# A change to a kernel

A Trainium2 kernel in raw Bass. Each change is traced through the code before it is run; then its result is given, and at the end why.

## The inputs

From the reference program:

~~~python
D_MODEL = 1024
BATCH = 1
SEQ = 256
DEPTH = 1
DEC_BATCH = 8
DEC_SEQ = 8
PAST_LEN = 2048
PAGE_SIZE = 128
N_META = 16
D_MIX = D_MODEL
C_A = D_MIX // 2
HEAD_A = 64
H_A = C_A // HEAD_A
C_B = D_MIX - C_A
CONV_W = 31
D_DECAY_LORA = 64
D_AAA_LORA = 64
D_GATE_LORA = 128
SHIFT_COLS = 3 * C_A + D_DECAY_LORA + D_AAA_LORA + D_GATE_LORA
IN_COLS = SHIFT_COLS + 2 * C_B
N_EXPERTS = 32
TOP_K = 4
D_FF = D_MODEL
SWIGLU_LIMIT = 7.0
SWIGLU_ALPHA = 1.702
MOE_BLOCK = 128
RMS_EPS = 1e-5
LN_EPS = 1e-5
GN_EPS = 64e-5
kernel_name = "rwkv7_conformer_conv_moe_hybrid_step"
~~~

The reference program's inputs, by name, type and shape:

~~~text
x_prompt: float32 [1, 256, 1024]
x_sample: float32 [8, 8, 1024]
state_wkv: float32 [1, 8, 8, 64, 64]
state_shift: float32 [1, 8, 1792]
state_conv: float32 [1, 8, 30, 512]
meta_tokens: float32 [16, 1024]
norm_mix: float32 [1, 1024]
w_in: float32 [1, 1024, 2816]
tshift_mu: float32 [1, 1792]
decay_w0: float32 [1, 512]
decay_w2: float32 [1, 64, 512]
iclr_a0: float32 [1, 512]
iclr_a2: float32 [1, 64, 512]
gate_g2: float32 [1, 128, 512]
k_k: float32 [1, 512]
k_a: float32 [1, 512]
r_k: float32 [1, 8, 64]
lnx_w: float32 [1, 512]
lnx_b: float32 [1, 512]
glu_b: float32 [1, 1024]
dw_weight: float32 [1, 31, 512]
dw_bias: float32 [1, 512]
conv_ln_w: float32 [1, 512]
conv_ln_b: float32 [1, 512]
w_out: float32 [1, 1024, 1024]
norm_ffn: float32 [1, 1024]
w_router: float32 [1, 1024, 32]
b_router: float32 [1, 32]
w_gate: float32 [1, 32, 1024, 1024]
b_gate: float32 [1, 32, 1024]
w_up: float32 [1, 32, 1024, 1024]
b_up: float32 [1, 32, 1024]
w_down: float32 [1, 32, 1024, 1024]
b_down: float32 [1, 32, 1024]
norm_final: float32 [1024]
~~~

## The kernel

This version passes the check below. Parts that the changes do not touch are left out, as marked.

~~~python
from contextlib import ExitStack
import concourse.bass as bass
from concourse import mybir
ALU = mybir.AluOpType
ACT = mybir.ActivationFunctionType
AX = mybir.AxisListType
F32 = mybir.dt.float32
BF16 = mybir.dt.bfloat16
I32 = mybir.dt.int32
U32 = mybir.dt.uint32
P = 128
DM = 1024
# ... lines 13 to 15 left out
NSEQ, SL = 8, 8
NSA = NSEQ * SL
NT = NPR + NSA
TILES = [(0, 128), (128, 128), (256, NT - 256)]
CA, CB = 512, 512
NH, HD = 8, 64
NPAIR = NH // 2
# ... lines 23 to 35 left out
C = 64
# ... lines 37 to 44 left out
def build(nc, a):
    ctx = ExitStack()
    with ctx:
        stage_sems = []
        def sem(name):
            return ctx.enter_context(nc.semaphore(name))
# ... lines 51 to 57 left out
        bank = ctx.enter_context(nc.psum_tensor("bank", [P, 8, 512], F32))
        ring = ctx.enter_context(nc.sbuf_tensor("ring", [P, RING, UNIT], F32))
        arena_words = 36800
        arena = ctx.enter_context(nc.sbuf_tensor("arena", [P, arena_words], F32))
        cursor = [0]
        def shaped(v, *shape):
            if len(shape) == 2:
                return v.rearrange("p (a b) -> p a b", b=shape[1])
            if len(shape) == 3:
                return v.rearrange("p (a b c) -> p a b c", b=shape[1], c=shape[2])
            return v
# ... lines 69 to 83 left out
        ident = take(P)
# ... lines 85 to 87 left out
        identc = take(C)
# ... lines 89 to 108 left out
        mixer_start = cursor[0]
        rT, kT, vT, sqT, kkT, bT, gT, bonT, yT, zT = [take(4, NT) for _ in range(10)]
        zs = take(NSEQ * NPAIR, HD)
# ... lines 112 to 115 left out
        strictL, same16 = take(C), take(C)
        sel2 = take(2, 32)
        cursor[0] = mixer_start + 16832
        eL, emL, eLx = [take(4, NT) for _ in range(3)]
# ... lines 120 to 125 left out
        out_stored = sem("out_stored")
        stores = [0]
# ... lines 128 to 132 left out
        def load_unit(sp, t):
            if 4 <= t < UNITS_IN:
                sp.wait_ge(unit_used, t - 3)
            if t < UNITS_IN:
                n = IN_ORDER[t]
                src = a["w_in"][0].rearrange("(c p) n -> p c n", p=P)[:, :, n * 256:(n + 1) * 256]
                sp.dma_start(slot(t, 256), src).then_inc(unit_landed[slot_no(t)], 16)
            else:
                u = OUT_ORDER[t - UNITS_IN]
                src = a["w_out"][0].rearrange("(c p) n -> p c n", p=P)[:, 2 * u:2 * u + 2, :]
                sp.dma_start(slot(t, DM), src).then_inc(unit_landed[slot_no(t)], 16)
# ... lines 144 to 148 left out
            def link(ins):
                n[0] += 1
                ins.then_inc(s, 1)
                eng.wait_ge(s, n[0])
# ... lines 153 to 157 left out
        kept = take(2, NT)
# ... lines 159 to 172 left out
        s0c = shaped(flat(xt)[:, 0:NSEQ * NPAIR * HD], NSEQ * NPAIR, HD)
        kroot, rksum = usig[:, 0, :], usig[:, 1, :]
        vrow = shaped(flat(zs)[:, 0:384], 3, P)
        rdiag = shaped(flat(zs)[:, 384:768], 3, P)
        cbuf = shaped(flat(zT)[:, 0:1024], 2, CB)
        junk = [flat(v)[:, 0:DM] for v in (rT, kT, vT)]
        xkeep = [eL[:, c, :] if c < 4 else emL[:, c - 4, :] for c in range(KC)]
        ktmp = yT
        zsq = yT
# ... lines 182 to 188 stand in the diff
        icol, irow, ixor, itmp, rowm = [yi[:, P * i:P * i + P].bitcast(I32) for i in range(5)]
        geq = shaped(yi[:, 640:640 + 7 * C], 7, C)
        cgrp = yi[:, 1088:1088 + P].bitcast(I32)
        level = shaped(flat(sqT)[:, 0:2 * C], 2, C)
# ... lines 193 to 196 left out
        LDtok = shaped(ring_flat[:, 3 * UNIT + 4 * NSEG * EXTS:3 * UNIT + 4 * NSEG * EXTS + 3 * CA], 3, CA)
        def by_eight(ap):
            return ap.rearrange("p (s t) -> p s t", t=SL)
# ... lines 200 to 209 left out
        R = {n: lsem("mix_" + n) for n in names}
# ... lines 211 to 222 left out
        def lay_sides(copy, src, side):
            for i in range(2):
                rows, k = slice(64 * i, 64 * i + 64), side if i == 0 else 1 - side
# ... lines 226 to 229 left out
        def load_vectors(eng, first, last):
            for k in range(first, last):
                name, n = vectors[k]
                at = sum(m for _, m in vectors[:k])
                src = a[name][0]
                if name == "r_k":
                    src = src.rearrange("h k -> (h k)")
                eng.dma_start(vrow[at:at + n, 0, :], src.rearrange("(c p) -> c p", p=P)).then_inc(R["rows_in"], 16)
        with nc.Block() as block:
            @block.sync
            def _(sp):
# ... lines 241 to 270 left out
                sp.dma_start(a["conv_sample"][0][:, 0:HIST - SL, :],
                             a["state_conv"][0][:, SL:HIST, :]).then_inc(out_stored, 16)
# ... lines 273 to 277 left out
            stores[0] = 4 + NSEQ
            @block.gpsimd
            def _(pool):
                T = nc.gpsimd
                T.iota(icol, [[1, P]], base=0, channel_multiplier=0).then_inc(R["iota_done"], 1)
                T.iota(irow, [[0, P]], base=0, channel_multiplier=1).then_inc(R["iota_done"], 1)
                T.memset(small[:, :], 1.0).then_inc(R["small_set"], 1)
                T.memset(prev[:, :, 0:1], 0.0)
# ... lines 286 to 294 stand in the diff
                lay_sides(copied, kT, 1)
            @block.scalar
            def _(act):
# ... lines 298 to 317 left out
                A.copy(vecS[:, :], bank[:, 7, 2 * P:2 * P + NSEQ * NBA]).then_inc(R["vec_ready"], 1)
                act.wait_ge(R["vec_ready"], 1)
                def evacuate(n):
                    cb = order[n]
                    src = bank[:, n % 4, 0:NT]
# ... lines 323 to 386 left out
                def exps(j):
# ... lines 388 to 391 left out
                    A.activation(eL[:, j, :], li, ACT.Exp).then_inc(R["exp_ready"], 1)
# ... lines 393 to 424 left out
                for b in range(4):
                    act.wait_ge(R["s0_turned"], b + 1)
                    A.copy(zs[:, 8 * b:8 * b + 8, :], bank[:, 4 + b, :].rearrange("p (m v) -> p m v", v=HD))\
                        .then_inc(R["s0_read"], 1)
# ... lines 429 to 438 left out
            def _(pe):
# ... lines 440 to 447 left out
                M.transpose(bank[:, 7, 400:400 + KC], vrow[0:KC, 0, :], ident[0:KC, 0:KC]).then_inc(R["g_turned"], 1)
# ... lines 449 to 488 left out
                M.transpose(bank[:, 7, 2 * P:2 * P + NSEQ * NBA], vrow[0:NSEQ * NBA, 2, :],
                            ident[0:NSEQ * NBA, 0:NSEQ * NBA]).then_inc(R["rows_turned"], 1)
# ... lines 491 to 572 left out
                for b in range(4):
# ... lines 574 to 580 left out
                    mm.then_inc(R["s0_turned"], 1)
                project(20)
                pe.wait_ge(R["rk_ready"], 1)
                pe.wait_ge(R["s0_read"], 1)
                head_sums(rkT).then_inc(R["rk_added"], 1)
                def bonus_rows():
                    pe.wait_ge(R["rk_added_read"], 1)
                    pe.wait_ge(R["s0_read"], 4)
# ... lines 589 to 593 left out
            def _(dve):
# ... lines 595 to 619 left out
                V.tensor_tensor(rdiag, b2(ident, 3), b3(small[:, 12:15], P), ALU.mult).then_inc(R["rdiag_ready"], 1)
# ... lines 621 to 675 left out
                def conv_steps():
                    for k, (h, tap, r) in enumerate((h, tap, r) for h in range(2) for tap in range(CW) for r in range(2)):
                        j = 2 * h + r
                        w = vecW[:, 4 * tap + j:4 * tap + j + 1]
                        src = ext[:, j, :, tap:tap + SL]
# ... lines 681 to 685 left out
                        else:
                            dve.wait_ge(R["conv_step"], k - 1)
                            V.scalar_tensor_tensor(dst, src, w, dst, ALU.mult, ALU.add).then_inc(R["conv_step"], 1)
# ... lines 689 to 768 left out
                for j in range(4):
                    last = V.scalar_tensor_tensor(rkT[:, j, :], rT[:, j, :], vecA[:, V_RK + j:V_RK + j + 1],
# ... lines 771 to 781 left out
        def at_word(o, *shape, dt=F32):
            n = 1
            for d in shape:
                n *= d
            words = (n + 1) // 2 if dt == BF16 else n
            assert mixer_start + o + words <= arena_words
            v = arena[:, mixer_start + o:mixer_start + o + words]
            if dt != F32:
                v = v.bitcast(dt)
            return shaped(v, *shape)
        def in_ring(o, *shape):
            n = 1
            for d in shape:
                n *= d
            v = ring.rearrange("p s n -> p (s n)")[:, o:o + n]
            if len(shape) == 2:
                return shaped(v, *shape)
            return v.rearrange("p (a b c d) -> p a b c d", b=shape[1], c=shape[2], d=shape[3])
        def pair_tile(v):
            return v.rearrange("p (q j c) -> p q j c", q=2, j=NPAIR)
        def side_tile(v):
# ... lines 803 to 810 stand in the diff
        E = [pair_tile(at_word(o, 512)) for o in (4736, 23424)]
        A = [pair_tile(at_word(20864 + 512 * p, 512)) for p in range(NP3)]
        AT = [pair_tile(at_word(22400 + 512 * p, 512)) for p in range(2)]
        B16 = 17 * 16
        inv = at_word(10752, 2 * B16)
        low = at_word(11296, 2 * B16)
        invp = at_word(11840, 256)
        Acol = at_word(15488, 32, 16)
        ATcol = at_word(31104, 32, 16)
        Aall = at_word(20864, 24, 4, 16)
        ATall = at_word(22400, 16, 4, 16)
        Wc, Wc5 = [at_word(30080 + 256 * n, NPAIR, C) for n in range(2)]
        KBH = at_word(30592, NPAIR, 2, C)
        seq4 = at_word(31952, 4)
        zsg = at_word(1344, 4, NT)
        sout = at_word(2688, NPAIR, 512)
        RKq = arena[:, mixer_start:mixer_start + 8 * 4 * NT].rearrange("p (w x) -> p w x", w=2)
        def rkq(i, j, ts, n):
            return RKq[64 * i:64 * i + 64, :, j * NT + ts:j * NT + ts + n]
        names = ["v_turned", "vtok_ready", "hat_ready",
                 "last_turned", "last_copied", "z_scaled", "z_sig", "zT_ready",
                 "kb_turned", "kbtok_ready", "sc_done", "sc_read", "blk_done",
# ... lines 833 to 839 stand in the diff
            return 2 * (l - 4) + p + 1
        def inv_blocks(v, s):
            return v.rearrange("p (n x) -> p n x", x=34 * s)[:, :, 0:32 * s].rearrange("p n (r c) -> p n r c", c=16)
        def inv_rows(v):
            return v.rearrange("p (b x) -> p b x", b=2)[:, :, 0:256]
        def bank2(b):
            return bank[:, b, :].rearrange("p (q j c) -> p q j c", q=2, j=NPAIR)
        def bank1(b):
            return bank[:, b, 0:256].rearrange("p (j c) -> p j c", j=NPAIR)
        def bankw(b):
# ... lines 850 to 861 stand in the diff
                sp.dma_start(a["conv_sample"][0, s, HIST - SL:HIST, :],
                             csT[SL * s:SL * s + SL, :]).then_inc(out_stored, 16)
            sp.wait_ge(S["last_copied"], 1)
            sp.dma_start(a["shift_prompt"][0, 0].rearrange("(b p) -> b p", p=P),
                         lastT[0:NBA, :]).then_inc(out_stored, 16)
            sp.dma_start(a["shift_sample"][0].rearrange("s (b p) -> (s b) p", p=P),
                         lastT[NBA:NBA * (1 + NSEQ), :]).then_inc(out_stored, 16)
# ... lines 869 to 876 stand in the diff
            pool.wait_ge(S["inv_set"], 1)
            T.memset(inv.rearrange("p (n x) -> p n x", x=17)[:, :, 0:1], 1.0).then_inc(S["inv_set"], 1)
            T.tensor_tensor(bonT, bonT, vT, ALU.mult).then_inc(S["bon_ready"], 1)
            pool.wait_ge(S["bon_ready"], 1)
            for p in range(2):
                pool.wait_ge(S["sc_read"], 2 * p + 2)
                for q in range(2):
                    for i in range(2):
                        T.tensor_tensor(Nm[p][side(i), q], SC[side(i), 2 * p + q, :, i, 1, :],
                                        b2(identc[side(i)], NPAIR), ALU.subtract).then_inc(S["n_ready"], 1)
                        pool.wait_ge(S["n_ready"], 4 * p + 2 * q + i + 1)
        def scan_act(act):
            act.wait_ge(S["last_turned"], 1)
            nc.scalar.copy(lastT[0:NBA * (1 + NSEQ), :], bank[0:NBA * (1 + NSEQ), 7, 0:P]).then_inc(S["last_copied"], 1)
            for j in range(4):
                nc.scalar.activation(zsg[:, j, :], zT[:, j, :], ACT.Sigmoid, bias=vecA[:, V_CLB + j:V_CLB + j + 1],
                                     scale=vecA[:, V_CLW + j:V_CLW + j + 1]).then_inc(S["z_sig"], 1)
            for p in range(NP3):
# ... lines 895 to 924 stand in the diff
                    nc.scalar.copy(AT[p], bank2(AT_BANK[p])).then_inc(S["at_ready"], 1)
                act.wait_ge(S["a_done"], step(l, p))
                nc.scalar.copy(A[p], bank2(A_BANK[l][p])).then_inc(S["a_ready"], 1)
            level(4, 0)
            level(4, 1)
            level(5, 0)
            level(5, 1)
# ... lines 932 to 938 stand in the diff
                negated(c // 2, c % 2, 2).then_inc(S["un_ready"], 1)
                if c == 0:
                    act.wait_ge(S["y5_done"], 1)
                    nc.scalar.copy(yT[:, :, SM:NT], bank1(4)).then_inc(S["y5_read"], 1)
                act.wait_ge(S["y_done"], c + 1)
                nc.scalar.copy(yT[:, :, ts:ts + n], bank1(5)[:, :, 0:n]).then_inc(S["y_read"], 1)
        def scan_pe(pe):
            M = nc.tensor
            def scores(c):
                ts, n = CH[c], 32 if c == 4 else C
                for i in range(2):
                    for j in range(NPAIR):
                        mm = M.matmul(bankw(SC_BANK[c] + i)[:, j, :, 0:n], KBX[side(i), c, j, :, :].rearrange("p s c -> p (s c)"),
                                      rkq(i, j, ts, n), start=True, stop=True)
                mm.then_inc(S["sc_done"], 1)
            def turn_v(p):
                for q in range(2):
                    ts = CH[2 * p + q]
                    for j in range(NPAIR):
                        for i in range(2):
# ... lines 959 to 971 stand in the diff
                scores(c)
# ... lines 973 to 986 stand in the diff
                    at = 16 * (2 * (g % 2) + b)
                    i = g // 2
                    mm = M.matmul(bank[32 * g:32 * g + 32, 6, 0:384].rearrange("p (u c) -> p u c", c=16),
                                  sel2[32 * g:32 * g + 32, b, :],
# ... lines 991 to 1004 stand in the diff
                        mm = M.matmul(bankw(6)[side(i), j, :, SL * s:SL * s + SL],
                                      zs[side(i), NPAIR * s + j, :], rkq(i, j, SM + SL * s, SL),
# ... lines 1007 to 1041 stand in the diff
                        for i in range(2):
                            mm = M.matmul(bank2(b)[side(i), q, j, :], lhs[side(i), q, j, :],
                                          rhs[side(i), q, j, :], start=True, stop=True)
# ... lines 1045 to 1051 stand in the diff
                    pe.wait_ge(S["at_ready"], p + 1)
                square(G_BANK[p], Nm[p], AT[p]).then_inc(S["g_done"], 1)
# ... lines 1054 to 1062 stand in the diff
            def each(b, lhs, rhs, n_out, n_free, first, last):
                for j in range(NPAIR):
                    for i in range(2):
                        mm = M.matmul(bank1(b)[64 * i:64 * i + n_out, j, 0:n_free], lhs(i, j), rhs(i, j),
                                      start=(first and j == 0), stop=(last and j == NPAIR - 1))
                return mm
            def rows(v, i, n):
                return v[64 * i:64 * i + n]
            def identity(i, j):
                return ident[side(i), side(i)]
            def chunk(c):
                return c // 2, c % 2, SZ[c], CH[c]
            def own_w(c, b, last=False):
                p, q, n, ts = chunk(c)
                return each(b, lambda i, j: rows(SC, 1 - i, n)[:, c, j, i, 1, 0:n],
# ... lines 1078 to 1084 stand in the diff
                return each(b, lambda i, j: VU[p][:, i, q, j, :], lambda i, j: SC[:, c, j, i, 0, 0:n],
# ... lines 1086 to 1092 stand in the diff
            level_a(4, 1)
            pe.wait_ge(S["own_done"], 1)
            each(1, lambda i, j: szb[side(i), j, 1, :], identity, 64, C, False, True).then_inc(S["w5_done"], 1)
            level_g(5, 0)
            level_g(5, 1)
# ... lines 1098 to 1105 stand in the diff
                    pe.wait_ge(S["e_ready"], 4)
                    pe.wait_ge(S["un5_ready"], 2)
                else:
                    pe.wait_ge(S["sout_ready"], j)
# ... lines 1110 to 1117 stand in the diff
                if c:
                    pe.wait_ge(S["s_ready"], c)
                    pe.wait_ge(S["own_done"], c + 1)
                    each(c % 2, lambda i, j: kkT[side(i), j, ts:ts + n], lambda i, j: Zc[side(i), j, :],
                         n, C, False, True).then_inc(S["w_done"], 1)
                    if c == 1:
                        pe.wait_ge(S["y5_read"], 1)
                    each(3 + c % 2, identity, lambda i, j: Zc[side(i), j, :], 64, C, True, False)
# ... lines 1126 to 1130 left out
                if c < 4:
                    pe.wait_ge(S["a_ready"], 3 + p)
                if c == 0:
                    pe.wait_ge(S["a_ready"], 4)
# ... lines 1135 to 1143 left out
                if c == 0:
                    each(4, identity, lambda i, j: szb[side(i), j, 0, :], 64, C, True, False)
                    pe.wait_ge(S["un5_ready"], 2)
                    output_y(5, 4, False).then_inc(S["y5_done"], 1)
# ... lines 1148 to 1156 left out
        def scan_dve(dve):
# ... lines 1158 to 1160 left out
            for k in range(2):
                last = V.tensor_tensor(KBH[:, :, k].rearrange("p j (s t) -> p j s t", t=SL),
                                       KBX[:, 5, :, k].rearrange("p j (s t) -> p j s t", t=SL), g_end, ALU.mult)
            last.then_inc(S["hat_ready"], 1)
            def masked(c, w0, w1, n=C):
                dst = SC[:, c, :, :, w0:w1, 0:n].rearrange("p j i w c -> p i j w c")
                src = bank[:, SC_BANK[c]:SC_BANK[c] + 2, :].rearrange("p i (j w c) -> p i j w c", j=NPAIR, w=2)
                src = src[:, :, :, w0:w1, 0:n]
                m = msel[:, int(c == 5), w0:w1, 0:n]
                if w1 - w0 == 2:
                    dst = dst.rearrange("p i j w c -> p i j (w c)")
                    src = src.rearrange("p i j w c -> p (i j) (w c)")
                    m = m.rearrange("p w c -> p (w c)").unsqueeze(1).broadcast_to([P, 8, 2 * C])
                    dst, src, m = dst, src.rearrange("p (i j) c -> p i j c", i=2), \
                        m.rearrange("p (i j) c -> p i j c", i=2)
# ... lines 1176 to 1216 stand in the diff
                t = products(s, invp[:, 0:n * s * s].rearrange("p (n r c) -> p n r c", r=s, c=s),
# ... lines 1218 to 1230 stand in the diff
                                bank2(G_BANK[p]).rearrange("p q j c -> p (q j) c"),
                                b2(clow[:, l - 4, :], 8), ALU.mult).then_inc(S["e_ready"], 1)
            def z_affine(j):
# ... lines 1234 to 1241 stand in the diff
            V.tensor_copy(Wc5, bank1(1)).then_inc(S["wc5_ready"], 1)
            z_affine(0)
            level(5, 0)
            level(5, 1)
# ... lines 1246 to 1252 stand in the diff
                    dve.wait_ge(S["w_done"], c + 1)
# ... lines 1254 to 1261 stand in the diff
                dve.wait_ge(S["z_done"], c + 1)
                V.tensor_tensor(Zc, bank1(3 + c % 2), g_end, ALU.mult).then_inc(S["s_ready"], 1)
                if c < 4:
# ... lines 1265 to 1318 left out
        left = bit(3, NE)
# ... lines 1320 to 1346 left out
        PIECES = {PER - 3: 4, PER - 2: 2, PER - 1: 4}
# ... lines 1348 to 1369 left out
        def project_z(pe, d, first=4, last=8):
# ... lines 1371 to 1391 left out
        with nc.Block() as block:
            @block.sync
            def _(sp):
                scan_sp(sp)
                sp.wait_ge(S["old_done"], 4)
# ... lines 1397 to 1400 left out
                sp.dma_start(brow, a["b_router"].broadcast_to([P, NE])).then_inc(F["wr_in"], 16)
# ... lines 1402 to 1408 left out
                sp.dma_start(a["wkv_prompt"][0, 0].rearrange("(j h) v k -> (h v) j k", h=2), zpT)\
                    .then_inc(out_stored, 16)
# ... lines 1411 to 1440 left out
                for k in range(PER):
# ... lines 1442 to 1444 left out
                    else:
                        w = a["w_up" if k == PER - 3 else "w_down"][0][NE - 1].rearrange("(u p q) n -> u p q n", u=2, q=4)
                        rows = 4 // PIECES[k]
# ... lines 1448 to 1460 left out
                for i in range(3):
                    sp.wait_ge(F["fin_ready"], i + 1)
                    if i == 0:
                        sp.dma_start(a["y_prompt"][0, 0:P - META, :], fin[META:P, 0, :]).then_inc(out_stored, 16)
                    elif i == 1:
                        sp.dma_start(a["y_prompt"][0, P - META:2 * P - META, :], fin[:, 1, :])\
                            .then_inc(out_stored, 16)
# ... lines 1468 to 1474 stand in the diff
                T = nc.gpsimd
                pool.wait_ge(F["x_in"], 16)
                for d in range(KC):
                    pool.wait_ge(F["zp_ready"], d + 1)
                    T.tensor_tensor(x2T[:, d, :], x2T[:, d, :], xTk[:, d, :], ALU.add).then_inc(F["zx_ready"], 1)
# ... lines 1480 to 1482 left out
                pstep(T.tensor_copy(bpart[0], brq))
                pstep(T.tensor_tensor(brq, brq, bpart[0], ALU.subtract))
                pstep(T.tensor_copy(bpart[1], brq))
                pstep(T.tensor_tensor(brq, brq, bpart[1], ALU.subtract))
                T.tensor_copy(bpart[2], brq).then_inc(F["bias_split"], 1)
            @block.scalar
            def _(act):
                scan_act(act)
                A = nc.scalar
                act.wait_ge(out_stored, 16 * stores[0])
# ... lines 1493 to 1497 left out
                A.copy(zpT, bank[:, 3, 0:NPAIR * HD].rearrange("p (j k) -> p j k", j=NPAIR)).then_inc(F["zp_copied"], 1)
# ... lines 1499 to 1531 left out
                    act.wait_ge(F["gat_done"], n)
                    A.copy(xg, bank[:, 5, :]).then_inc(F["xg_ready"], 1)
                act.wait_ge(F["bias_split"], 1)
# ... lines 1535 to 1541 stand in the diff
                def sigmoid(at):
                    act.wait_ge(F["t1_ready"], at(1, 1))
                    A.activation(sg, t1, ACT.Sigmoid, scale=ALPHA).then_inc(F["sg_ready"], 1)
# ... lines 1545 to 1547 left out
                def take_down(at, skipped=0):
                    act.wait_ge(F["gcol_ready"], at(1, 1 - skipped))
                    act.wait_ge(unit_used, at(EU, UPRE + EU))
                    A.activation(y1, bank[:, 2, :], ACT.Identity, scale=gcol).then_inc(F["y1_ready"], 1)
# ... lines 1552 to 1595 left out
                def root(i, k):
                    n = TILES[i][1]
                    act.wait_ge(F["fin_sq"], k)
                    A.activation(small[0:n, 36 + i:37 + i], small[0:n, 40 + i:41 + i], ACT.Sqrt,
                                 bias=eps_fin[0:n, :], scale=1.0 / DM).then_inc(F["fin_root"], 1)
# ... lines 1601 to 1617 left out
                act.dma_start(a["y_prompt"][0, 2 * P - META:SEQ, :], fin[0:META, 2, :]).then_inc(out_stored, 16)
            @block.tensor
            def _(pe):
# ... lines 1621 to 1627 left out
                def head_rows(v, done):
                    for j in range(4):
                        M.matmul(bank[:, 4 + j, 0:NT], spread[32 * j:32 * j + 32, :], v[32 * j:32 * j + 32, :],
                                 start=True, stop=True).then_inc(F[done], 1)
                for d in range(1, KC):
                    if d > 1:
                        project_z(pe, d)
                    if d == 1:
# ... lines 1636 to 1642 left out
                        pe.wait_ge(S["y5_read"], 1)
                        pe.wait_ge(S["y_read"], 5)
                        head_sums(4, yT).then_inc(F["ysum_done"], 1)
                    if d == 2:
                        pe.wait_ge(S["sout_ready"], 4)
# ... lines 1648 to 1907 left out
            def _(dve):
# ... lines 1909 to 1911 left out
                dve.wait_ge(out_stored, 16 * stores[0])
# ... lines 1913 to 1922 left out
                for j in range(4):
                    last = V.scalar_tensor_tensor(bonT[:, j, :], bonT[:, j, :], vecA[:, V_LB + j:V_LB + j + 1],
# ... lines 1925 to 1957 left out
                for i in range(3):
                    last = V.scalar_tensor_tensor(logits[:, i, :], bank[:, 6, NE * i:NE * i + NE],
# ... lines 1960 to 1969 left out
                V.tensor_tensor(mask, left, logits, ALU.not_equal).then_inc(F["mask_ready"], 1)
                V.tensor_tensor(ex, logits, best[:, :, 0:1].broadcast_to([P, 3, NE]), ALU.subtract)\
# ... lines 1972 to 1978 left out
                last.then_inc(F["p_ready"], 1)
                V.tensor_copy(cnt, bank[:, 3, NE * 3:NE * 4])
# ... lines 1981 to 1987 stand in the diff
                                    gffn.rearrange("p (m h) -> p m h", h=2).unsqueeze(3).broadcast_to([P, 4, 2, C]),
                                    ALU.mult).then_inc(F["x_ready"], 1)
                take_x(1)
                dve.wait_ge(F["ex_ready"], 1)
                for i in range(3):
                    last = V.tensor_tensor_reduce(out=ex[:, i, :], in0=ex[:, i, :], in1=mask[:, i, :], scale=1.0,
# ... lines 1994 to 2010 left out
                def make_table():
# ... lines 2012 to 2015 left out
                    src, dst = incA, incB
                    for d in (1, 2, 4, 8, 16):
                        V.tensor_copy(dst[:, 0:d], src[:, 0:d])
                        link(V.tensor_tensor(dst[:, d:NE], src[:, d:NE], src[:, 0:NE - d], ALU.add))
                        src, dst = dst, src
# ... lines 2021 to 2069 left out
                def split_rows(at, skipped=0):
# ... lines 2071 to 2074 left out
                    V.tensor_tensor(y3, yr, y2, ALU.subtract).then_inc(F["y3_ready"], 1)
# ... lines 2076 to 2133 left out
                def scale(i, k, rows=None):
# ... lines 2135 to 2137 left out
                    if rows is None:
                        rows = acc[0:n, i, :].rearrange("p (h d) -> p h d", h=2)
# ... lines 2140 to 2180 left out
~~~

## The check

Each version is built for the chip and then run in the instruction-level simulator with its race detector on. The run must end, and the outputs must be finite and agree with the reference within bounds. A version can fail by a data race, a semaphore race, a deadlock, NaN or inf, wrong values, a read of memory that it has not written, or a refusal by the build. The simulator fills memory that was never written with NaN and refuses most reads of bytes that still belong to an earlier tile. The race detector takes semaphore waits and drains, with what follows from them, as order. Queue order serves between TensorE's matmuls and transposes, except in the row-tile case below; on another engine it does not order a compute instruction's write after an earlier compute instruction's read, whatever the distance. It also counts as data races, when nothing orders them, two engines on one PSUM bank and 32-partition quadrant, reads included; two matmuls from different row tiles of one tiling mode into one bank and quadrant; and two Pool instructions in which different Q7 cores both read or both write the same 16 partitions, the cores being counted from each operand's start partition. A wait on an engine's compute instruction covers its earlier compute instructions. Most reads of SBUF or PSUM bytes last written under another tensor's name are refused, padding included.

## Change 1, to the kernel above

~~~diff
--- before.py
+++ after.py
@@ -182,7 +182,7 @@
         CH, SZ = [0, 64, 128, 192, 256, NPR], [64, 64, 64, 64, 16, 64]
         SM = CH[5]
         KBX = flat(xt).rearrange("p (x j s c) -> p x j s c", x=6, j=4, s=2)
-        diagG = arena[:, mixer_start + 18176:mixer_start + 20224].rearrange("p (j s k) -> p j s k", j=4, s=NSEQ)
+        zsg_old = arena[:, mixer_start + 18176:mixer_start + 20224].rearrange("p (j s r v) -> p j s r v", j=4, s=4, r=2)
         zvar = arena[:, mixer_start + 31616:mixer_start + 31616 + NT]
         rkT = sqT
         yi = flat(yT)
@@ -286,9 +286,12 @@
                 T.memset(uf[:, :, 0:HIST], 0.0).then_inc(R["pads_set"], 1)
                 pool.wait_ge(R["rk_ready"], 1)
                 link = chain(pool, R["pool_step"])
-                link(T.tensor_tensor(diagG, identc.unsqueeze(1).unsqueeze(1).broadcast_to([P, 4, NSEQ, HD]),
-                                     eL[:, :, SM + SL - 1:NT:SL].unsqueeze(3).broadcast_to([P, 4, NSEQ, HD]), ALU.mult))
-                pool.wait_ge(R["s0_turned"], 4)
+                pool.wait_ge(R["s0_read"], 4)
+                for j in range(4):
+                    g_old = eL[:, j, SM + SL - 1:NT:SL].rearrange("p (r s) -> p r s", r=2)
+                    link(T.tensor_tensor(zsg_old[:, j].rearrange("p s r v -> p r s v"),
+                                         zs.rearrange("p (r s j) v -> p r s j v", r=2, j=4)[:, :, :, j, :],
+                                         g_old.unsqueeze(3).broadcast_to([P, 2, 4, HD]), ALU.mult))
                 link(T.memset(KBX[:, 4, :, :, SZ[4]:C], 0.0))
                 def copied(out, src):
                     link(T.tensor_copy(out, src))
@@ -803,8 +806,8 @@
             return v.rearrange("p (i q j c) -> p i q j c", i=2, q=2, j=NPAIR)
         NP3 = 3
         VU = [side_tile(in_ring(1024 * p, 1024, 1)[:, :, 0]) for p in range(NP3)]
-        KB = [side_tile(in_ring(3072 + 1024 * p, 1024, 1)[:, :, 0]) for p in range(NP3)]
-        KBxx = in_ring(6144, 2 * NPAIR * 4, HD).rearrange("p (i j s) k -> p i j s k", i=2, j=NPAIR)
+        KB = [in_ring(3072 + 512 * c, 2 * NPAIR, HD).rearrange("p (j i) k -> p j i k", j=NPAIR) for c in range(6)]
+        KBxx = in_ring(6144, 2 * NPAIR * 4, HD).rearrange("p (j i s) k -> p j i s k", i=2, j=NPAIR)
         szb = at_word(20224, NPAIR, 2, C)
         SC = at_word(23936, 6144).rearrange("p (x j i w c) -> p x j i w c", x=6, j=NPAIR, i=2, w=2)
         Nm = [pair_tile(at_word(6720 + 512 * p, 512)) for p in range(2)]
@@ -833,7 +836,7 @@
                  "inv_set", "inv_step", "atcol_ready", "a0_ready", "n_ready", "at0_ready",
                  "g_done", "e_ready", "a_done", "at_done", "a_ready", "at_ready",
                  "kx_ready", "sz_done", "sz_read", "own_done", "w5_done", "wc5_ready", "u5_done", "un5_ready",
-                 "y5_done", "y5_read", "old_done", "old_read", "st_done", "sout_ready",
+                 "y5_done", "y5_read", "key_done", "old_done", "old_read", "st_done", "sout_ready",
                  "w_done", "wc_ready", "u_done", "un_ready", "z_done", "s_ready", "y_done", "y_read", "bon_ready"]
         S = {n: lsem("scan_" + n) for n in names}
         def step(l, p):
@@ -850,12 +853,10 @@
             return bank[:, b, :].rearrange("p (j w c) -> p j w c", j=NPAIR, w=2)
         def side(i):
             return slice(64 * i, 64 * i + 64)
-        SC_BANK = [0, 2, 4, 6, 0, 2]
-        V_BANK = [5, 4, 7]
-        KB_BANK = [0, 2, 4]
-        OLD_BANK = [0, 2, 4, 0]
-        G_BANK, AT_BANK = (7, 6), (2, 3)
-        A_BANK = {4: (4, 5), 5: (2, 3)}
+        SC_BANK = [0, 2, 4, 6, 2, 0]
+        V_BANK = [4, 5, 7]
+        G_BANK, AT_BANK = (7, 6), (4, 5)
+        A_BANK = {4: (2, 3), 5: (4, 5)}
         def scan_sp(sp):
             sp.dma_start(a["conv_prompt"][0, 0], cpT[0:HIST, :]).then_inc(out_stored, 16)
             for s in range(NSEQ):
@@ -869,8 +870,11 @@
             sp.wait_ge(out_stored, 16 * stores[0])
             for j in range(NPAIR):
                 sp.wait_ge(S["sout_ready"], j + 1)
-                sp.dma_start(a["wkv_sample"][0].rearrange("s (j h) v k -> j (h v) s k", h=2)[j],
-                             shaped(sout[:, j, :], NSEQ, HD)).then_inc(out_stored, 16)
+                for r in range(2):
+                    for i in range(2):
+                        sp.dma_start(a["wkv_sample"][0][4 * r:4 * r + 4, 2 * j + i].rearrange("s v k -> v s k"),
+                                     sout[side(r), j, :].rearrange("p (s h k) -> p s h k", s=4, h=2)[:, :, i, :])\
+                            .then_inc(out_stored, 16)
         def scan_pool(pool):
             T = nc.gpsimd
             T.memset(inv, 0.0).then_inc(S["inv_set"], 1)
@@ -895,30 +899,26 @@
                 act.wait_ge(S["v_turned"], p + 1)
                 for i in range(2):
                     nc.scalar.copy(VU[p][side(1 - i), i], bank2(V_BANK[p])[side(1 - i)]).then_inc(S["vtok_ready"], 1)
-            for p in range(NP3):
-                act.wait_ge(S["kb_turned"], p + 1)
-                for i in range(2):
-                    nc.scalar.copy(KB[p][:, i], bank2(KB_BANK[p] + i)).then_inc(S["kbtok_ready"], 1)
-            act.wait_ge(S["kbtok_ready"], 2 * NP3)
+            for c in range(6):
+                act.wait_ge(S["kb_turned"], c + 1)
+                nc.scalar.copy(KB[c].rearrange("p j i k -> p (j i k)"), bank[:, c, :]).then_inc(S["kbtok_ready"], 1)
+            act.wait_ge(S["kbtok_ready"], 6)
             act.wait_ge(S["hat_ready"], 1)
             for s in range(4):
-                last = nc.scalar.activation(KBxx[:, :, :, s, :], KB[2][:, :, 1], ACT.Identity, scale=seq4[:, s:s + 1])
+                last = nc.scalar.activation(KBxx[:, :, :, s, :], KB[5], ACT.Identity, scale=seq4[:, s:s + 1])
             last.then_inc(S["kx_ready"], 1)
             act.wait_ge(S["sz_done"], 1)
             nc.scalar.copy(szb, bankw(6)).then_inc(S["sz_read"], 1)
-            def keep_old(j):
+            act.wait_ge(S["atcol_ready"], 1)
+            for p in range(2):
+                for b in range(4):
+                    last = nc.scalar.activation(ATall[:, 8 * p:8 * p + 8, b, :], ATcol[:, 8 * p:8 * p + 8, :], ACT.Identity,
+                                                scale=same16[:, 16 * b:16 * b + 1])
+                last.then_inc(S["at0_ready"], 1)
+            act.wait_ge(S["bon_ready"], 1)
+            for j in range(NPAIR):
                 act.wait_ge(S["old_done"], j + 1)
-                nc.scalar.copy(shaped(sout[:, j, :], 2, 256), bank[:, OLD_BANK[j]:OLD_BANK[j] + 2, 0:256])\
-                    .then_inc(S["old_read"], 1)
-            act.wait_ge(S["bon_ready"], 1)
-            for j in range(3):
-                keep_old(j)
-            act.wait_ge(S["atcol_ready"], 1)
-            for b in range(4):
-                last = nc.scalar.activation(ATall[:, :, b, :], ATcol[:, 0:16, :], ACT.Identity,
-                                            scale=same16[:, 16 * b:16 * b + 1])
-            last.then_inc(S["at0_ready"], 1)
-            keep_old(3)
+                nc.scalar.copy(sout[:, j, :], bank[:, j, :]).then_inc(S["old_read"], 1)
             def level(l, p):
                 if l == 4:
                     act.wait_ge(S["at_done"], p + 1)
@@ -932,7 +932,7 @@
             def negated(p, q, b):
                 return nc.scalar.activation(VU[p][0:64, 0, q], bank1(b)[0:64], ACT.Identity, scale=-1.0)
             act.wait_ge(S["u5_done"], 1)
-            negated(2, 1, 5).then_inc(S["un5_ready"], 1)
+            negated(2, 1, 3).then_inc(S["un5_ready"], 1)
             for c in range(5):
                 n, ts = SZ[c], CH[c]
                 act.wait_ge(S["u_done"], c + 1)
@@ -959,13 +959,10 @@
                             mm = M.matmul(bank2(V_BANK[p])[side(1 - i), q, j, :], vT[side(i), j, ts:ts + C],
                                           ident[side(i), side(i)], start=True, stop=True)
                 mm.then_inc(S["v_turned"], 1)
-            def turn_kb(p):
-                for q in range(2):
-                    for j in range(NPAIR):
-                        for i in range(2):
-                            src = KBH[side(i), j] if (p, q) == (2, 1) else KBX[side(i), 2 * p + q, j]
-                            mm = M.matmul(bank2(KB_BANK[p] + i)[:, q, j, :], src.rearrange("p s c -> p (s c)"),
-                                          ident[side(i), side(i)], start=True, stop=True)
+            def turn_kb(c):
+                for j in range(NPAIR):
+                    src = KBH[:, j] if c == 5 else KBX[:, c, j]
+                    mm = M.transpose(bank[:, c, P * j:P * j + P], src.rearrange("p s c -> p (s c)"), ident)
                 mm.then_inc(S["kb_turned"], 1)
             M.transpose(bank[0:NBA * (1 + NSEQ), 7, 0:P], lastc[:, :], ident).then_inc(S["last_turned"], 1)
             for c in range(3):
@@ -973,14 +970,11 @@
             pe.wait_ge(S["last_copied"], 1)
             scores(3)
             pe.wait_ge(S["sc_read"], 1)
+            scores(5)
+            pe.wait_ge(S["sc_read"], 2)
             scores(4)
-            pe.wait_ge(S["sc_read"], 2)
-            scores(5)
             pe.wait_ge(S["sc_read"], 3)
             turn_v(0)
-            turn_v(1)
-            pe.wait_ge(S["sc_read"], 4)
-            M.matmul(bank[:, 6, 384:512], ident, ident, start=True, stop=True)
             pe.wait_ge(S["sc_read"], 6)
             for b in range(2):
                 for g in range(4):
@@ -991,14 +985,19 @@
                                   SC[32 * g:32 * g + 32, :, :, i, 1, at:at + 16].rearrange("p x j c -> p (x j) c"),
                                   start=(b == 0), stop=(b == 1))
             mm.then_inc(S["blk_done"], 1)
+            turn_v(1)
             turn_v(2)
             pe.wait_ge(S["sc_read"], 7)
             turn_kb(0)
+            turn_kb(1)
             pe.wait_ge(S["sc_read"], 8)
-            turn_kb(1)
+            turn_kb(2)
+            turn_kb(3)
+            pe.wait_ge(S["vtok_ready"], 2)
+            turn_kb(4)
             pe.wait_ge(S["hat_ready"], 1)
             pe.wait_ge(S["vtok_ready"], 4)
-            turn_kb(2)
+            turn_kb(5)
             def old_states(j):
                 for s in range(NSEQ):
                     for i in range(2):
@@ -1007,35 +1006,27 @@
                                       start=True, stop=True)
                 return mm
             def kept_states(j):
-                for s in range(NSEQ):
-                    for i in range(2):
-                        M.matmul(bank[side(i), OLD_BANK[j] + s // 4, HD * (s % 4):HD * (s % 4) + HD],
-                                 zs[side(i), NPAIR * s + j, :], diagG[side(i), j, s, :],
-                                 start=(s % 4 == 0), stop=False)
-            def key_states(j):
-                for r in range(2):
-                    for i in range(2):
+                for s in range(4):
+                    M.transpose(bank[:, j, P * s:P * s + P], zsg_old[:, j, s].rearrange("p r v -> p (r v)"), ident)
+            def key_states(i, done):
+                for j in range(NPAIR):
+                    for r in range(2):
                         at = 64 * (1 - i) + 32 * r
-                        mm = M.matmul(bank[side(i), OLD_BANK[j] + r, 0:256], VU[2][at:at + 32, i, 1, j, :],
-                                      KBxx[at:at + 32, i, j], start=False, stop=True)
-                mm.then_inc(S["old_done"], 1)
+                        mm = M.matmul(bank[side(r), j, :].rearrange("p (s i k) -> p s i k", s=4, i=2)[:, :, i, :],
+                                      VU[2][at:at + 32, i, 1, j, :], KBxx[at:at + 32, j, i], start=False, stop=True)
+                    mm.then_inc(done, 1)
             pe.wait_ge(S["inv_step"], 1)
+            for j in range(NPAIR - 1):
+                old_states(j)
             for j in range(NPAIR):
-                mm = old_states(j)
-            mm.then_inc(S["sz_done"], 1)
-            pe.wait_ge(S["kbtok_ready"], 2)
-            kept_states(0)
-            pe.wait_ge(S["kbtok_ready"], 4)
-            kept_states(1)
-            pe.wait_ge(S["kbtok_ready"], 6)
-            kept_states(2)
+                pe.wait_ge(S["kbtok_ready"], j + 1)
+                kept_states(j)
             pe.wait_ge(S["vtok_ready"], 6)
             pe.wait_ge(S["kx_ready"], 1)
-            for j in range(3):
-                key_states(j)
-            pe.wait_ge(S["old_read"], 1)
-            kept_states(3)
-            key_states(3)
+            key_states(0, S["key_done"])
+            old_states(3).then_inc(S["sz_done"], 1)
+            pe.wait_ge(S["key_done"], NPAIR)
+            key_states(1, S["old_done"])
             def square(b, lhs, rhs):
                 for q in range(2):
                     for j in range(NPAIR):
@@ -1045,7 +1036,7 @@
                 return mm
             def level_g(l, p):
                 if l == 4:
-                    pe.wait_ge(S["at0_ready"], 1)
+                    pe.wait_ge(S["at0_ready"], p + 1)
                     pe.wait_ge(S["n_ready"], 4 * p + 4)
                     pe.wait_ge(S["sz_read"], 1)
                 else:
@@ -1054,9 +1045,10 @@
             def level_a(l, p):
                 pe.wait_ge(S["e_ready"], step(l, p))
                 if l == 4:
-                    pe.wait_ge(S["a0_ready"], 1)
-                    pe.wait_ge(S["old_read"], 3)
+                    pe.wait_ge(S["a0_ready"], p + 1)
+                    pe.wait_ge(S["kbtok_ready"], 5 + p)
                     square(AT_BANK[p], A[p], E[p]).then_inc(S["at_done"], 1)
+                    pe.wait_ge(S["old_read"], 3 + p)
                 else:
                     pe.wait_ge(S["a_ready"], p + 1)
                 square(A_BANK[l][p], E[p], A[p]).then_inc(S["a_done"], 1)
@@ -1078,7 +1070,7 @@
                             lambda i, j: rows(VU[p], 1 - i, n)[:, i, q, j, :], n, C, True, last)
             def update_z(c, b, first):
                 p, q, n, ts = chunk(c)
-                return each(b, lambda i, j: KB[p][:, i, q, j, :], lambda i, j: VU[p][:, i, q, j, :],
+                return each(b, lambda i, j: KB[c][:, j, i, :], lambda i, j: VU[p][:, i, q, j, :],
                             64, C, first, True)
             def output_y(c, b, first):
                 p, q, n, ts = chunk(c)
@@ -1086,7 +1078,7 @@
                             64, n, first, True)
             level_g(4, 0)
             level_g(4, 1)
-            pe.wait_ge(S["old_read"], 4)
+            pe.wait_ge(S["old_read"], 2)
             own_w(5, 1).then_inc(S["own_done"], 1)
             own_w(0, 0, last=True).then_inc(S["w_done"], 1)
             level_a(4, 0)
@@ -1098,8 +1090,9 @@
             level_a(5, 0)
             level_a(5, 1)
             pe.wait_ge(S["wc5_ready"], 1)
-            pe.wait_ge(S["a0_ready"], 2)
-            each(5, lambda i, j: A[2][side(i), 1, j, :], lambda i, j: Wc5[side(i), j, :],
+            pe.wait_ge(S["a0_ready"], 3)
+            pe.wait_ge(S["a_ready"], 2)
+            each(3, lambda i, j: A[2][side(i), 1, j, :], lambda i, j: Wc5[side(i), j, :],
                  64, C, True, True).then_inc(S["u5_done"], 1)
             def state(j):
                 if j == 0:
@@ -1110,8 +1103,8 @@
                 for r in range(2):
                     for i in range(2):
                         at = 64 * i + 32 * r
-                        mm = M.matmul(bank[side(i), 6 + r, 0:256], VU[2][at:at + 32, i, 1, j, :],
-                                      KBxx[at:at + 32, i, j], start=True, stop=True)
+                        mm = M.matmul(bank[side(r), 6 + i, 0:256], VU[2][at:at + 32, i, 1, j, :],
+                                      KBxx[at:at + 32, j, i], start=True, stop=True)
                 mm.then_inc(S["st_done"], 1)
             for c in range(5):
                 p, q, n, ts = chunk(c)
@@ -1176,41 +1169,42 @@
                 else:
                     dst, src = dst[:, :, :, 0], src[:, :, :, 0]
                     m = m[:, 0].unsqueeze(1).unsqueeze(1).broadcast_to([P, 2, NPAIR, n])
-                dve.wait_ge(S["sc_done"], c + 1)
+                dve.wait_ge(S["sc_done"], (1, 2, 3, 4, 6, 5)[c])
                 V.tensor_tensor(dst, src, m, ALU.mult).then_inc(S["sc_read"], 1)
             for c in range(4):
                 masked(c, 0, 2)
-            masked(4, 1, 2)
+            V.memset(bank[:, 6, 384:512], 0.0)
             masked(5, 1, 2)
+            masked(4, 1, 2, 32)
+            masked(5, 0, 1)
             masked(4, 0, 1, 16)
-            masked(5, 0, 1)
             link = chain(dve, S["inv_step"])
             dve.wait_ge(S["blk_done"], 1)
             link(V.transpose(inv_rows(low).rearrange("p b (r c) -> p c b r", c=16),
                              bank[:, 6, :].rearrange("p (u c) -> p c u", c=16)))
             dve.wait_ge(S["inv_set"], 2)
-            def invt(n):
-                return at_word(22400, 1024)[:, 0:n] if n == 1024 else at_word(31616, 256)[:, 0:n]
             def products(s, left, right):
                 n = 16 // s
-                t = invt(n * s * s * s).rearrange("p (n r c k) -> p n r c k", r=s, c=s, k=s)
-                if s < 8:
-                    for k in range(s):
-                        last = V.tensor_tensor(t[:, :, :, :, k], left[:, :, :, k:k + 1].broadcast_to([P, n, s, s]),
-                                               right[:, :, k, :].unsqueeze(2).broadcast_to([P, n, s, s]), ALU.mult)
-                else:
-                    for m in range(n):
-                        last = V.tensor_tensor(t[:, m], left[:, m].unsqueeze(2).broadcast_to([P, s, s, s]),
-                                               right[:, m].rearrange("p k c -> p c k").unsqueeze(1)
-                                               .broadcast_to([P, s, s, s]), ALU.mult)
+                t = at_word(31616, 256)[:, 0:n * s * s * s].rearrange("p (n r c k) -> p n r c k", r=s, c=s, k=s)
+                for k in range(s):
+                    last = V.tensor_tensor(t[:, :, :, :, k], left[:, :, :, k:k + 1].broadcast_to([P, n, s, s]),
+                                           right[:, :, k, :].unsqueeze(2).broadcast_to([P, n, s, s]), ALU.mult)
                 link(last)
-                return invt(n * s * s * s).rearrange("p (x k) -> p x k", k=s)
+                return t.rearrange("p n r c k -> p (n r c) k")
+            t8 = at_word(2688, 1024).rearrange("p (n r k c) -> p n r k c", n=2, r=8, k=8)
+            def products8(left, right):
+                for m in range(2):
+                    last = V.tensor_tensor(t8[:, m], left[:, m].unsqueeze(3).broadcast_to([P, 8, 8, 8]),
+                                           right[:, m].unsqueeze(1).broadcast_to([P, 8, 8, 8]), ALU.mult)
+                link(last)
+                rows = t8.rearrange("p n r k c -> p (n r) (k c)")
+                for half in (32, 16):
+                    link(V.tensor_tensor(rows[:, :, 0:half], rows[:, :, 0:half], rows[:, :, half:2 * half], ALU.add))
+                return t8[:, :, :, 0, :], t8[:, :, :, 1, :]
             i2, l2 = inv_blocks(inv, 1), inv_blocks(low, 1)
             link(V.tensor_scalar(i2[:, :, 0, 1:2], l2[:, :, 0, 1:2], -1.0, None, ALU.mult))
-            for s in (2, 4, 8):
+            for s in (2, 4):
                 n = 16 // s
-                if s == 8:
-                    dve.wait_ge(S["kb_turned"], 3)
                 x, y = inv_blocks(inv, s), inv_blocks(low, s)
                 t = products(s, x[:, :, 0:s, 0:s], y[:, :, 0:s, s:2 * s])
                 link(V.tensor_reduce(invp[:, 0:n * s * s], t, AX.X, ALU.add))
@@ -1218,13 +1212,21 @@
                              x[:, :, s:2 * s, s:2 * s])
                 link(V.tensor_reduce(x[:, :, 0:s, s:2 * s], t.rearrange("p (n r c) k -> p n r c k", r=s, c=s),
                                      AX.X, ALU.add, negate=True))
+            x, y = inv_blocks(inv, 8), inv_blocks(low, 8)
+            dve.wait_ge(S["v_turned"], 3)
+            dve.wait_ge(S["bon_ready"], 1)
+            p8 = invp[:, 0:128].rearrange("p (n r c) -> p n r c", n=2, r=8)
+            first, second = products8(x[:, :, 0:8, 0:8], y[:, :, 0:8, 8:16])
+            link(V.tensor_tensor(p8, first, second, ALU.add))
+            first, second = products8(p8, x[:, :, 8:16, 8:16])
+            link(V.scalar_tensor_tensor(x[:, :, 0:8, 8:16], first, -1.0, second, ALU.mult, ALU.subtract))
             V.transpose(ATcol.rearrange("p u r -> p r u"), inv_rows(inv).rearrange("p b (r c) -> p r b c", c=16))\
                 .then_inc(S["atcol_ready"], 1)
             link(V.transpose(Acol.rearrange("p u c -> p c u"), inv_rows(inv).rearrange("p b (r c) -> p c b r", c=16)))
-            blocks = same16.rearrange("p (b c) -> p b c", c=16)
-            for u, n in ((0, 16), (16, 8)):
-                V.tensor_tensor(Aall[:, u:u + n], Acol[:, u:u + n].unsqueeze(2).broadcast_to([P, n, 4, 16]),
-                                blocks.unsqueeze(1).broadcast_to([P, n, 4, 16]), ALU.mult).then_inc(S["a0_ready"], 1)
+            def spread_a(p):
+                V.tensor_tensor(Aall[:, 8 * p:8 * p + 8], Acol[:, 8 * p:8 * p + 8].unsqueeze(2).broadcast_to([P, 8, 4, 16]),
+                                same16.rearrange("p (b c) -> p b c", c=16).unsqueeze(1).broadcast_to([P, 8, 4, 16]),
+                                ALU.mult).then_inc(S["a0_ready"], 1)
             def level(l, p):
                 dve.wait_ge(S["g_done"], step(l, p))
                 V.tensor_tensor(E[p].rearrange("p q j c -> p (q j) c"),
@@ -1234,8 +1236,12 @@
                 dve.wait_ge(S["z_sig"], j + 1)
                 V.tensor_scalar(zT[:, j, :], zT[:, j, :], vecA[:, V_CLW + j:V_CLW + j + 1],
                                 vecA[:, V_CLB + j:V_CLB + j + 1], ALU.mult, ALU.add).then_inc(S["z_scaled"], 1)
+            dve.wait_ge(S["kb_turned"], 6)
+            spread_a(0)
             level(4, 0)
+            spread_a(1)
             level(4, 1)
+            spread_a(2)
             dve.wait_ge(S["w_done"], 1)
             V.tensor_copy(Wc, bank1(0)).then_inc(S["wc_ready"], 1)
             dve.wait_ge(S["w5_done"], 1)
@@ -1246,7 +1252,7 @@
             def negated(p, q, b):
                 return V.tensor_scalar(VU[p][64:128, 1, q], bank1(b)[64:128], -1.0, None, ALU.mult)
             dve.wait_ge(S["u5_done"], 1)
-            negated(2, 1, 5).then_inc(S["un5_ready"], 1)
+            negated(2, 1, 3).then_inc(S["un5_ready"], 1)
             for c in range(5):
                 n, ts = SZ[c], CH[c]
                 if c:
@@ -1254,8 +1260,9 @@
                     V.tensor_copy(Wc, bank1(c % 2)).then_inc(S["wc_ready"], 1)
                     dve.wait_ge(S["old_read"], c)
                     dve.wait_ge(S["st_done"], c)
-                    kept = shaped(sout[:, c - 1, :], 2, 256)
-                    V.tensor_tensor(kept, bank[:, 6:8, 0:256], kept, ALU.add).then_inc(S["sout_ready"], 1)
+                    kept = sout[:, c - 1, :].rearrange("p (s i k) -> p i s k", s=4, i=2)
+                    V.tensor_tensor(kept, bank[:, 6:8, 0:256].rearrange("p i (s k) -> p i s k", s=4), kept, ALU.add)\
+                        .then_inc(S["sout_ready"], 1)
                 dve.wait_ge(S["u_done"], c + 1)
                 negated(c // 2, c % 2, 2).then_inc(S["un_ready"], 1)
                 g_end = eL[:, :, ts + n - 1:ts + n].broadcast_to([P, NPAIR, C])
@@ -1468,7 +1475,7 @@
                     else:
                         sp.dma_start(a["y_sample"].rearrange("s t d -> (s t) d"), fin[META:META + NSA, 2, :])\
                             .then_inc(out_stored, 16)
-                sp.wait_ge(out_stored, 16 * (stores[0] + 5 + 4))
+                sp.wait_ge(out_stored, 16 * (stores[0] + 17 + 4))
             @block.gpsimd
             def _(pool):
                 scan_pool(pool)
@@ -1535,7 +1542,7 @@
                 take_rows(1)
                 act.wait_ge(F["top_ready"], 1)
                 A.activation(ex, ex, ACT.Exp).then_inc(F["ex_ready"], 1)
-                act.wait_ge(out_stored, 16 * (stores[0] + 5))
+                act.wait_ge(out_stored, 16 * (stores[0] + 17))
                 for i, (t0, n) in enumerate(TILES):
                     A.activation(h[0:n, i, :], acc[0:n, i, :], ACT.Identity, scale=small[0:n, 28 + i:29 + i])\
                         .then_inc(F["h_ready"], 1)
@@ -1981,7 +1988,7 @@
                 V.memset(blockbase[:, 0:NE], 0.0)
                 link(V.tensor_copy(blocktab[:, 0:NE], exp_iota))
                 dve.wait_ge(F["gffn_in"], 32)
-                dve.wait_ge(out_stored, 16 * (stores[0] + 5))
+                dve.wait_ge(out_stored, 16 * (stores[0] + 17))
                 def take_x(n):
                     dve.wait_ge(F["x_done"], n)
                     V.tensor_tensor(xT, bank[:, 5, :].rearrange("p (m h s) -> p m h s", h=2, s=C),
~~~

### Trace

1. The hunks in order:
   - `diagG` becomes `zsg_old`: same arena words 18176 to 20224, new shape.
   - Pool now multiplies `zs` by `eL` into `zsg_old`, behind `s0_read` >= 4.
   - `KB` becomes six views at 3072+512c in the ring; `KBxx` is reordered to (j i s).
   - `key_done` is added. `SC_BANK`, `V_BANK`, `AT_BANK` and `A_BANK` change; `KB_BANK` and `OLD_BANK` go.
   - `wkv_sample` is stored by 16 DMAs instead of 4.
   - ScalarE copies `KB[c]` from bank c, splits `ATall` in two, and evacuates `sout` from bank j.
   - `turn_kb` and `kept_states` become transposes. `scores(5)` precedes `scores(4)`.
   - The PE matmul of `ident` into bank 6, columns 384:512, goes.
   - `key_states`, `level_g`, `level_a`, `update_z`, `u5` and `state` follow the new banks, views or waits.
   - VectorE gains `V.memset(bank[:, 6, 384:512], 0.0)`, a new mask order, `products8` and `spread_a`.
   - The store counts go from 5 to 17.

2. Pool's `zsg_old`. Size 4·4·2·64 = 2048 words, which fits 18176 to 20224. `zs` index m = 4s+j splits as (r s j) = (2,4,4), so r=1, s=3, j=3 gives 31. Is `zs` written first? ScalarE's four copies raise `s0_read` and Pool waits for 4. The dropped `s0_turned` wait is implied, because ScalarE waited for `s0_turned` b+1 before each copy. This closes.

3. Store counts. `stores[0]` = 4+8 = 12 does not include the scan's samples. Before: 4 sample stores plus `wkv_prompt` = 5. Now: 4·2·2 + 1 = 17. All three waits are updated. Closed.

4. Score banks. PE issues 0 (banks 0,1), 1 (2,3), 2 (4,5), 3 (6,7), then 5 into 0,1 after `sc_read` 1, then 4 into 2,3 after `sc_read` 2. `sc_done` is therefore 5 for c=5 and 6 for c=4, and the tuple `(1, 2, 3, 4, 6, 5)[c]` agrees. `turn_v(0)` goes to bank 4 after `sc_read` 3, which covers mask 2. `turn_kb(0)` and `(1)` wait for 7, the last mask of c=5; `(2)` and `(3)` wait for 8, the last of c=4. Banks 4 and 5 wait for `vtok_ready` 2 and 4. These close.

5. The memset. VectorE's order is:
   `for c in range(4): masked(c, 0, 2)`
   `V.memset(bank[:, 6, 384:512], 0.0)`
   `masked(5, 1, 2)`.
   What did the instruction in front of it read? `masked(3, 0, 2)` has `SC_BANK[3]` = 6, so `src` is banks 6 and 7, (j w c) with j=4, w=2, c=64: all 512 columns of each. Columns 384:512 of bank 6 are j=3. The memset writes exactly those columns on all 128 partitions.

6. Is there a wait between that read and that write? `masked` waits at its own head, `dve.wait_ge(S["sc_done"], ...)`, for value 4 at c=3, then issues the `tensor_tensor` with `.then_inc(S["sc_read"], 1)`. The memset follows with no `dve.wait_ge` of any kind. The next wait, `sc_done` 5, stands after it. VectorE never waits for `sc_read` 4, the value that mask 3 itself raises when finished.

7. Does queue order serve? The check says that off TensorE it does not order a write after an earlier read, whatever the distance. The Trainium skill's VectorE page likewise warns that its DRAIN is not a data-visibility fence. The earlier version wrote these columns on PE behind `pe.wait_ge(S["sc_read"], 4)`; that wait left with the matmul. The read and the write are unordered on every schedule. PE's later block matmuls wait for `sc_read` 6 and are ordered after the memset, which does not help the earlier pair.

8. The kept-state accumulation. `kept_states(j)` makes four fp32 transposes into bank j, then `key_states` adds with `start=False`. Before, only s%4 == 0 had `start=True`. Do four transposes leave all bits set? The Trainium skill's PSUM page says a `first_mm` write clears the bits of the whole 2 KiB bank, and reports packed transposes that all carry that flag. If `M.transpose` sets it, as that report suggests, only columns 384:512 keep their bits after s=3; `key_states` would overwrite columns 0:384 and lose the kept states of three of the four sequences per half. The flag of `M.transpose` is not printed, so this is a probable second fault.

9. Row tiles in `key_states`. For i=0 the row tiles are 64 and 96, writing partitions 0–63 (r=0) and 64–127 (r=1): different quadrants. For i=1 the tiles are 0 and 32 into the same quadrants, behind `pe.wait_ge(S["key_done"], NPAIR)`, 4 increments. In `state`, bank 6+i separates i and `side(r)` separates r. No conflict.

10. `products8`. `t8` at 2688 to 3712 lies over `vT` (words 2688 to 4032, with 4·NT = 1344). Its readers are `turn_v`, covered by `v_turned` 3, and Pool's `bonT` product, covered by `bon_ready` 1. Both waits are present, and each rewrite of `t8` follows a `link`. `sout`'s later writes over the same words follow `old_done`; ScalarE waits for `atcol_ready` before that, which comes after the last `link` on `t8`. Closed.

11. Later banks. `level_a` writes banks 4 and 5 after `kbtok_ready` 5+p, and 2 and 3 after `old_read` 3+p. `own_w` to banks 1 and 0 waits for `old_read` 2. `u5` to bank 3 waits for `a_ready` 2. `AT_BANK` is reused at level 5 after `at_ready`. These close.

12. `masked(4, 1, 2, 32)` now leaves `SC[4]` columns 32:64 of w=1 unwritten, while the block matmuls for g=1 and 3 read columns 32 to 63 of every x. Whether earlier bytes there are written and finite depends on left-out lines; no verdict rests on this.

13. Weighing. Step 7 needs no unseen line and is met early in the scan: the memset overwrites bank 6 columns that mask 3 reads, with nothing ordering them. Step 8 is a probable fault later, and step 12 is open. The forecast is a data race on bank 6.

Verdict before the run: it fails with a data race (chance of passing: 5 in 100).

### Result

The version was refused by the build.

~~~text
AssertionError: scalar_tensor_tensor: out lowers to [[36800, 128], [272, 2], [16, 8], [1, 8]], which has 3 free dimensions of more than one element; the compiler back end takes at most two besides the partition dimension (contiguous dimensions merge: slice or rearrange the operand so that they do, or issue one scalar_tensor_tensor per outer index) (the compiler back end: "ScalarTensorTensor instruction requires 2D or 3D inputs")
  line 2185, in kernel: build(nc, aps)
  line 1914, in build: @block.vector
  line 1916, in _: scan_dve(dve)
  line 1222, in scan_dve: link(V.scalar_tensor_tensor(x[:, :, 0:8, 8:16], first, -1.0, second, ALU.mult, ALU.subtract))
~~~

## Why change 1 failed

Another version passed the same check. Against the failing version (the hunks that bear on the fault; 2 others are left out):

~~~diff
--- before.py
+++ after.py
@@ -1200,7 +1202,7 @@
                 rows = t8.rearrange("p n r k c -> p (n r) (k c)")
                 for half in (32, 16):
                     link(V.tensor_tensor(rows[:, :, 0:half], rows[:, :, 0:half], rows[:, :, half:2 * half], ALU.add))
-                return t8[:, :, :, 0, :], t8[:, :, :, 1, :]
+                return rows[:, :, 0:8], rows[:, :, 8:16]
             i2, l2 = inv_blocks(inv, 1), inv_blocks(low, 1)
             link(V.tensor_scalar(i2[:, :, 0, 1:2], l2[:, :, 0, 1:2], -1.0, None, ALU.mult))
             for s in (2, 4):
@@ -1217,9 +1219,11 @@
             dve.wait_ge(S["bon_ready"], 1)
             p8 = invp[:, 0:128].rearrange("p (n r c) -> p n r c", n=2, r=8)
             first, second = products8(x[:, :, 0:8, 0:8], y[:, :, 0:8, 8:16])
-            link(V.tensor_tensor(p8, first, second, ALU.add))
+            link(V.scalar_tensor_tensor(invp[:, 0:128].rearrange("p (x c) -> p x c", c=8), first, -1.0, second,
+                                        ALU.mult, ALU.subtract))
             first, second = products8(p8, x[:, :, 8:16, 8:16])
-            link(V.scalar_tensor_tensor(x[:, :, 0:8, 8:16], first, -1.0, second, ALU.mult, ALU.subtract))
+            link(V.tensor_tensor(x[:, :, 0:8, 8:16], first.rearrange("p (n r) c -> p n r c", n=2),
+                                 second.rearrange("p (n r) c -> p n r c", n=2), ALU.add))
             V.transpose(ATcol.rearrange("p u r -> p r u"), inv_rows(inv).rearrange("p b (r c) -> p r b c", c=16))\
                 .then_inc(S["atcol_ready"], 1)
             link(V.transpose(Acol.rearrange("p u c -> p c u"), inv_rows(inv).rearrange("p b (r c) -> p c b r", c=16)))
~~~

The last line of the doubling at size 8 causes the refusal: `link(V.scalar_tensor_tensor(x[:, :, 0:8, 8:16], first, -1.0, second, ALU.mult, ALU.subtract))`. `x` is `inv_blocks(inv, 8)`, which views `inv` (2·17·16 = 544 words) as n = 2 blocks with step 34·8 = 272 and rows of 16. The slice is therefore [272, 2], [16, 8], [1, 8]. No two of these merge: 8 rows of step 16 span 128, not 272, and 8 columns do not fill a row of 16. That leaves three free dimensions, and the message states the deciding rule: `scalar_tensor_tensor` takes at most two besides the partition dimension.

The repair cures it. The strided output goes to a `tensor_tensor` ADD, which is not under that limit in the passing build. The negation moves to the first product, whose output `invp[:, 0:128]` is contiguous, [8, 16 rows] by 8. `products8` now returns `rows[:, :, 0:8]` and `rows[:, :, 8:16]`, two free dimensions each. The algebra holds: `first`·(−1) − `second` gives minus the sum, and the second product is linear in `p8`.

On a chip. The build refuses this version, so no program exists and nothing reaches a chip.

The trace in hindsight. Step 10 went wrong. It examined `products8` only for where `t8` lies and which waits guard it, ended "Closed.", and never lowered the operands of the new `V.scalar_tensor_tensor`. Unfolding `inv_blocks` with s = 8 gives steps 272, 16 and 1, visibly unmergeable; the two-dimension limit itself is printed only in the message. The replaced line wrote a similar slice through `V.tensor_reduce`, so the change of instruction was the cue.

Steps 5 to 7 name a memset fault for the race detector, which never ran because the build was refused first. The hunks printed above do not show whether the passing version changed these lines. No run shows the race in the failing version (not run). Step 8's suspicion about `kept_states` is likewise not run.

Step 7's DRAIN citation concerns read-after-write, not this write after a read.

To carry over. When a change moves a strided result onto `scalar_tensor_tensor`, write out each operand's [step, count] list, merge what is contiguous, and count the free dimensions against two before tracing any ordering.
